# A change to a kernel

A Trainium2 kernel in raw Bass. Each change is traced through the code before it is run; then its result is given, and at the end why.

## The inputs

From the reference program:

~~~python
D_MODEL = 1024
BATCH = 1
SEQ = 512
DEPTH = 2
PLE_DIM = 256
HEAD_DIM = 64
SB_WIDTH = D_MODEL // 4
SB_HEADS = SB_WIDTH // HEAD_DIM
MLA_WIDTH = D_MODEL // 2
MLA_HEADS = MLA_WIDTH // HEAD_DIM
MLA_NOPE_DIM = 64
MLA_ROPE_DIM = 32
MLA_V_DIM = HEAD_DIM
MLA_Q_RANK = 384
MLA_KV_RANK = 256
CONV_WIDTH = D_MODEL // 4
CONV_K = 3
MIX_WIDTH = SB_WIDTH + MLA_WIDTH + CONV_WIDTH
IN_SIZES = (SB_WIDTH, SB_WIDTH, SB_WIDTH,
            MLA_Q_RANK, MLA_KV_RANK, MLA_ROPE_DIM,
            CONV_WIDTH, CONV_WIDTH, CONV_WIDTH)
IN_WIDTH = sum(IN_SIZES)
D_FF = 2816
Q_BLOCK = 128
ROPE_BASE = 10000.0
EPS = 1e-6
NEG_INF = -1e30
N_HEADS_A = 12
N_KV_A = 4
IDX_HEADS = 8
IDX_DIM = 64
IDX_ROPE_DIM = 32
TOPK_MAX = 256
DIL_PATTERNS = ((128, 1), (512, 4), (2048, 16))
HEADS_PER_DIL = 4
N_MEM_HEADS = 4
MEM_TOKENS = 256
D_FF_2 = ((8 * D_MODEL // 3 + 255) // 256) * 256
BLK = 128
ROPE_THETA = 10000.0
NEG = -1e30
A_IN = sum(A_SIZES)
B_IN = sum(B_SIZES)
def setup_inputs(seed=0):
    out = dict(first_inputs(seed))
    for name, value in second_inputs(seed + 1).items():
        if name != "x":
            out[name + "_2"] = value
    return out
def setup_inputs(seed=0):
    import zlib
    import numpy as np
    out = dict(_drawn_inputs(seed))
    spreads = {}
    factors = {'g_mla_q': 6.565,
     'g_mla_kv': 4.512,
     'g_ple_pre': 3.488,
     'l0_norm_mix_2': 7.922,
     'l0_norm_mem_2': 8.0,
     'l0_norm_ffn_2': 7.766,
     'l1_norm_mix_2': 8.0,
     'l1_norm_mem_2': 22.373,
     'l1_norm_ffn_2': 21.551}
    for name, (base, spread) in spreads.items():
        noise = np.random.default_rng([zlib.crc32(name.encode()), seed]).standard_normal(out[name].shape)
        drawn = base * np.exp(spread * noise) if base else spread * noise
        out[name] = __import__('jax').numpy.asarray(drawn.astype(out[name].dtype))
    for name, factor in factors.items():
        out[name] = (out[name] * factor).astype(out[name].dtype)
    return out
~~~

## The kernel

This version passes the check below. Parts that the changes do not touch are left out, as marked.

~~~python
from contextlib import ExitStack, contextmanager
import numpy as np
import concourse.bass as bass
from concourse import mybir
P = 128
D, S, DEPTH = 1024, 512, 2
KD = D // P
QB = S // P
PLE = 256
HD = 64
FF = 2816
KF = FF // P
QR, KVR = 384, 256
KQ, KKV = QR // P, KVR // P
MH, NOPE, ROPE = 8, 64, 32
MQ = NOPE + ROPE
SBH = 4
# ... lines 18 to 24 left out
TAKEN = -3e38
# ... lines 26 to 31 left out
IN_A, IN_DSA, IN_DIL = 18, 18, 20
# ... lines 33 to 35 left out
V_MQ, V_MKV, V_CONV = 64, 67, 69
# ... lines 37 to 40 left out
C_ID, C_TRI, C_ONEN, C_PMLA, C_PFULL, C_PIDX = range(0, 6 * P, P)
NC_F = 6 * P
# ... lines 43 to 53 left out
class Counts:
# ... lines 55 to 63 left out
    def full(self, s, k=1):
        self.items[s.name] = self.items.get(s.name, 0) + k
        return self._value(s) + self.credit.get(s.name, 0)
    def room(self, s, k=1):
        self.items[s.name] = self.items.get(s.name, 0) + k
        return self._value(s)
    def now(self, s):
        return self._value(s) + self.credit.get(s.name, 0)
    @contextmanager
    def loop(self, n):
        self.calls += 1
        key = (str(self.e.engine), self.calls)
        self.e.nop(nofuse=True)
        with self.e.Fori(0, n) as i:
            before = dict(self.items)
            self.loops.append((i, self.trips.get(key, {})))
            yield i
            self.loops.pop()
        per = {s: v - before.get(s, 0) for s, v in self.items.items()}
        self.trips[key] = per
        for s, v in per.items():
            self.items[s] = before.get(s, 0) + n * v
def program(nc, A, trips):
# ... lines 87 to 93 left out
    def sb(name, shape, dt=F32, offset=None):
# ... lines 95 to 97 left out
    KB = 1024
    X = sb("X", [P, KD, S])
    HHo, HLo = region(16 * KB), region(16 * KB)
    HH = sb("HH", [P, KD, S], F32R, offset=HHo)
# ... lines 102 to 104 left out
    RY = sb("RY", [P, S])
    YSS = sb("YSS", [P, S])
# ... lines 107 to 109 left out
    T = sb("T", [P, 2, S], offset=To)
    MRAW = sb("MRAW", [P, NM], offset=To)
    Yo = region(16 * KB)
    Y = sb("Y", [P, KD, S], offset=Yo)
    GS, US = Y[:, 0:2], Y[:, 2:4]
    cf = sb("cf", [P, NC_F])
# ... lines 116 to 119 left out
    tabM = sb("tabM", [P, 2, S])
# ... lines 121 to 124 left out
    WIT = sb("WIT", [P, QB, IDXH])
# ... lines 126 to 132 left out
    PROJ = sb("PROJ", [P, 20, S], offset=ar)
    QM = sb("QM", [P, MH, S], offset=ar + 40 * KB)
# ... lines 135 to 138 left out
    CH = sb("CH", [P, KQ + KKV, S], F32R, offset=ar + 56 * KB)
    CL = sb("CL", [P, KQ + KKV, S], F32R, offset=ar + 66 * KB)
# ... lines 141 to 157 left out
    PRT = {"mla": sb("PRTa", [P, 4 * S], offset=SQo)}
# ... lines 159 to 167 left out
    PA, PB, PC, PD = (ctx.enter_context(nc.psum_tensor(f"ps{x}", [P, 2, S], F32)) for x in "ABCD")
    MS_Y, MS_X = PD[:, 0], PD[:, 1]
    credit = {}
    def sem(name, start=0):
        credit[name] = start
        return ctx.enter_context(nc.semaphore(name))
# ... lines 174 to 194 left out
    pj_done = sem("pj_done", 2)
    vt_ready, vt_done = sem("vt_ready"), sem("vt_done", 2)
    z_ready, zl_ready, zsp_ready, e_ready, w_ready = map(sem, ("z_ready", "zl_ready", "zsp_ready", "e_ready", "w_ready"))
    sbo_ready = sem("sbo_ready")
    cv_ready = sem("cv_ready")
# ... lines 200 to 210 stand in the diff
    p_in, p_ready = sem("p_in"), sem("p_ready")
    em_done = sem("em_done")
    mem_in, late_in = sem("mem_in"), sem("late_in")
# ... lines 214 to 216 left out
    saved = {k: nc.dram_tensor(f"table_{k}", (P, 2, S), F32, kind="Internal").ap() for k in "FI"}
    ident, tri, onen = cf[:, C_ID:C_ID + P], cf[:, C_TRI:C_TRI + P], cf[:, C_ONEN:C_ONEN + P]
    W_AT = DEPTH * NV
# ... lines 220 to 225 stand in the diff
                for h in (2 * c, 2 * c + 1):
                    n = (b + 1) * P
                    q = QM[0:MQ, h, b * P:(b + 1) * P]
                    yield h, q, [(PROJ[0:MQ, h, 0:n], mb[:, M_CAUSAL:M_CAUSAL + P], b * P, 0, n)], \
                        [VTM[:, j, h * HD:(h + 1) * HD] for j in range(b + 1)], slice(b * P, (b + 1) * P)
    def dsa_rows():
        for c in range(6):
            for b in range(QB):
                for half in range(2):
# ... lines 235 to 237 left out
                    yield 2 * c + half, PROJ[r, c, b * P:(b + 1) * P], \
                        [(PROJ[r, 6 + c // 3, 0:n], SEL[b][:, :], 0, 0, n)], \
# ... lines 240 to 272 left out
    def score_bank(which, i):
        if which == "dil":
            return (PA, PB)[i % 2][:, :, :].rearrange("p a n -> p (a n)")
        return (PA, PB)[i % 4 // 2][:, i % 2]
# ... lines 277 to 289 left out
    def groups(blocks):
        return [(g, min(4, blocks - g)) for g in range(0, blocks, 4)]
    def pairs_of(which):
# ... lines 293 to 300 stand in the diff
            return [(PROJ[:, c], P, tabF, C_PFULL) for c in range(8)]
        return [(PROJ[:, 6 * g + c], P, tabF, C_PFULL) for g in range(3) for c in range(4)]
    def v_list(which):
        if which == "sb":
            return [([PROJ[:, C_SV + c, b * P:(b + 1) * P] for b in range(QB)], VT[:, 0, :, c * P:(c + 1) * P]) for c in range(2)]
        if which == "mla":
            return [([PROJ[:, C_SV + c, b * P:(b + 1) * P] for b in range(QB)], VTM[:, :, c * P:(c + 1) * P]) for c in range(4)]
        if which == "dsa":
            return [([PROJ[:, 8 + c, b * P:(b + 1) * P] for b in range(QB)], VT[:, 0, :, c * P:(c + 1) * P]) for c in range(2)]
        if which in ("mem_dsa", "mem_dil"):
            return [([KVM[:, 2 + c, b * P:(b + 1) * P] for b in range(MB)], VMEM[which[4:]][:, :, c * P:(c + 1) * P]) for c in range(2)]
        out = [([PROJ[:, 4 + c, b * P:(b + 1) * P] for b in range(QB)], VT[:, 0, :, c * P:(c + 1) * P]) for c in range(2)]
        for g in (1, 2):
            out += [([PROJ[:, 6 * g + 4 + c, b::QB] for b in range(QB)], VT[:, g, :, c * P:(c + 1) * P]) for c in range(2)]
        return out
    em_bank = lambda m: (PA, PB)[m // 2 % 2][:, m % 2]
    gate_bank = lambda m: (PA[:, 0], PA[:, 1], PC[:, 0])[m % 3]
# ... lines 318 to 320 left out
    SB_UNITS = [(h, b) for h in range(SBH) for b in reversed(range(QB))]
# ... lines 322 to 326 left out
    def _(sp):
        n = Counts(sp, credit, trips)
        turn = 0
# ... lines 330 to 368 left out
    def _(pool):
# ... lines 370 to 372 left out
        turn = 0
        def split(j, tiles):
            w = tiles * P
            pool.wait_ge(landed[j], n.full(landed[j], 16))
            pool.tensor_tensor(WH[j][:, 0:w], raw[j][:, 0:w], zero[:, 0:1].broadcast_to([P, w]), ALU.subtract).then_inc(w_hi, 1)
            pool.wait_ge(w_hi, n.full(w_hi))
            pool.tensor_tensor(WL[j][:, 0:w], raw[j][:, 0:w], WH[j][:, 0:w], ALU.subtract).then_inc(w_split, 1)
        def ring(pieces, tiles=TILES):
# ... lines 381 to 384 left out
        def rounds(pieces, tiles=TILES):
# ... lines 386 to 423 left out
    def _(pe):
# ... lines 425 to 431 left out
        def piece(slot, out, hi, lo, tiles, start=True, stop=True, cols=(0, P), first_tile=0, done=piece_used):
# ... lines 433 to 484 left out
        def whole(out, slot=None):
            slot = next_slot() if slot is None else slot
            pe.wait_ge(w_split, n.full(w_split))
            piece(slot, out, HH, HL, KD)
        def mean_square_x():
            pe.wait_ge(xsum_ready, n.full(xsum_ready))
            pe.matmul(MS_X, onen, Y[:, 0], start=True, stop=True).then_inc(xms_ready, 1)
        def ffn(normed=True, embedding=False):
# ... lines 493 to 504 left out
            def gate_and_up(m):
                pe.wait_ge(gu_free, n.room(gu_free))
# ... lines 507 to 512 left out
            pe.wait_ge(gu_free, n.room(gu_free, 2))
# ... lines 514 to 516 left out
            with n.loop(2):
                for m in range(4):
                    output_room(normed)
                    for q, tiles in enumerate(DOWN):
                        pe.wait_ge(hid_ready, hid + 8 * q + tiles)
# ... lines 522 to 537 left out
        def output_room(normed):
            if normed:
                pe.wait_ge(out_free, n.room(out_free))
            else:
                pe.wait_ge(x_ready, n.full(x_ready) - 2)
        def mean_square_y():
            pe.wait_ge(yss_step, n.full(yss_step, KD - 2))
            pe.matmul(MS_Y, onen, YSS[:], start=True, stop=False)
            pe.wait_ge(ysq_ready, n.full(ysq_ready, KD))
            pe.matmul(MS_Y, onen, SQ[:, 1], start=False, stop=True).then_inc(ms_ready, 1)
        def squares(k, width=S, out=MS_X, some=None):
            for i in some or range(k):
                pe.wait_ge(sq_ready, n.full(sq_ready))
                pe.matmul(out[:, 0:width], onen, SQ[:, i % 2, 0:width],
                          start=i == 0, stop=i == k - 1).then_inc(sq_used, 1)
        def project_mix():
            first_four([mix_bank(p) for p in range(4)])
            whole(mix_bank(4), RING)
# ... lines 556 to 565 stand in the diff
            pe.wait_ge(em_done, n.now(em_done))
            for g in range(2, KD):
                if g >= 4:
                    pe.wait_ge(pj_done, n.now(pj_done) + g - 1)
# ... lines 570 to 593 stand in the diff
                h, b = SB_UNITS[u]
                pe.wait_ge(zsp_ready, n.full(zsp_ready))
                for k in range(b, QB):
                    o = sb_bank(b)[:, (k - b) * P:]
# ... lines 598 to 605 left out
                                   start=b == 0, stop=b == QB - 1, skip_group_check=True)
                mm.then_inc(sbo_ready, 1)
            def latent_head(m):
# ... lines 609 to 622 stand in the diff
                if u % 2 == 1 and u // 2 < MH:
# ... lines 624 to 629 stand in the diff
            n.full(w_ready, len(SB_UNITS))
        def turn(which):
            pe.wait_ge(vt_done, n.now(vt_done))
            pe.wait_ge(pt_done, n.now(pt_done))
            rotate(rope_list(which))
        def rotate(ropes):
            for v, (src, rows, tab, perm) in enumerate(ropes):
                pe.wait_ge(rot_done, n.room(rot_done))
                pe.matmul(PC[0:rows, v % 2], cf[0:rows, perm:perm + rows], src[0:rows], start=True, stop=True).then_inc(rot_ready, 1)
        def attend(which):
            pairs = pairs_of(which)
# ... lines 641 to 647 stand in the diff
                if j >= ahead:
                    pe.wait_ge(p_exp, exp_base + 2 * (j - ahead) + 2)
                last = len(pairs[j][0][2]) - 1
                for s in range(last + 1):
                    for x, (h, q, segs, values, cols) in enumerate(pairs[j]):
                        qa, key, mask, at_mask, at_key, w = (q, *segs[s]) if q is not None else segs[s]
                        mm = pe.matmul(score_bank(which, 2 * j + x)[:, at_key:at_key + w], qa, key, start=at_key % S == 0,
                                       stop=mask is None, skip_group_check=True)
                for x, (h, q, segs, values, cols) in enumerate(pairs[j]):
                    for seg in segs:
                        mask, at_mask = seg[-4], seg[-3]
                        if mask is not None:
# ... lines 660 to 662 left out
            def turn_pair(j):
# ... lines 664 to 666 left out
                for g, m in groups(len(blocks)):
                    pe.wait_ge(pt_done, n.room(pt_done))
                    for b in range(m):
                        t = pe.transpose(PC[:, turns % 2, b * P:(b + 1) * P], blocks[g + b], ident)
                    t.then_inc(pt_ready, 1)
# ... lines 672 to 677 stand in the diff
                pe.wait_ge(pt_done, turned_base + weighed)
                blocks = len(pairs[j][0][3])
                for b in range(blocks):
                    for x, (h, q, segs, values, cols) in enumerate(pairs[j]):
# ... lines 682 to 693 left out
            n.full(ol_ready, len(pairs) // 4)
        def out_projection(which, normed=True):
            pe.wait_ge(ol_ready, n.now(ol_ready))
            pe.wait_ge(pt_done, n.now(pt_done))
# ... lines 698 to 706 left out
        def next_piece(p, between=None):
            pe.wait_ge(pj_done, n.room(pj_done))
# ... lines 709 to 714 left out
        def project_dsa():
# ... lines 716 to 724 left out
            def weights_and_logits():
                pe.wait_ge(rot_done, n.now(rot_done))
                pe.wait_ge(vt_done, n.room(vt_done))
                for b in range(QB):
                    t = pe.transpose(PC[:, 0, b * P:(b + 1) * P], PROJ[:, 15, b * P:(b + 1) * P], ident)
                t.then_inc(vt_ready, 1)
# ... lines 731 to 736 left out
            ropes = rope_list("idx")
# ... lines 738 to 751 left out
            pe.wait_ge(lr_ready, n.now(lr_ready))
        def project_dil():
# ... lines 754 to 757 left out
            ropes = rope_list("dil")
            for p in range(2, IN_DIL):
                next_piece(p)
                g, c = p // 6, p % 6
                if g < 3 and c >= 4:
                    rotate(ropes[4 * g + 2 * (c - 4):4 * g + 2 * (c - 4) + 2])
                if p in (4, 5, 18, 19):
                    memory_squares((4, 5, 18, 19).index(p))
        def memory_heads():
            pe.wait_ge(ch_ready, n.full(ch_ready, KD))
            pe.wait_ge(cl_ready, n.full(cl_ready, KD))
            for c in range(4):
                pe.wait_ge(pj_done, n.room(pj_done))
                pe.wait_ge(w_split, n.full(w_split))
                piece(next_slot(), PA[:, c % 2, 0:MEM], NH, NL, KD)
        pe.wait_ge(cf_in, 16)
        with n.loop(DEPTH):
# ... lines 775 to 788 stand in the diff
            n.full(x_ready, 2 * KD)
            project_gates()
            mean_square_y()
            n.full(x_ready, KD)
        for kind in ("dsa", "dil"):
            if kind == "dsa":
                project_dsa()
                memory_heads()
                turn("dsa")
                to_tokens("mem_dsa")
                to_tokens("dsa")
# ... lines 800 to 811 left out
            else:
                pe.wait_ge(ol_ready, n.now(ol_ready))
                pe.wait_ge(pt_done, n.now(pt_done))
# ... lines 815 to 823 left out
    def _(act):
        n = Counts(act, credit, trips)
        def load(dst, src, s):
            act.dma_start(dst, src).then_inc(s, 16)
        act.sem_inc(out_free, 2)
        act.sem_inc(vt_done, 2)
# ... lines 830 to 840 left out
        def rstd(src, out, size, ready, extra=0.0, w=S):
            act.activation(out[:, 0:w], src[:, 0:w], ACT.Ln, scale=-1.0 / size, bias=epsc[:, 0:1]).then_inc(act_step, 1)
            act.wait_ge(act_step, n.full(act_step))
            act.activation(out[:, 0:w], out[:, 0:w], ACT.Exp, scale=-0.5, bias=0.0 if not extra else lnsc[:, 0:1]).then_inc(ready, 1)
        def embed(m):
            done = piece_used if m % 4 == 3 else part_done
            act.wait_ge(done, n.full(done))
            act.activation(PROJ[:, m], em_bank(m), ACT.Copy).then_inc(em_done, 1)
        def pre_norm(gain, first=False, embedding=False):
            for k in range(KD):
# ... lines 851 to 854 left out
                if gain is not None:
                    act.activation(HH[:, k], X[:, k], ACT.Copy, scale=gain(k)).then_inc(hh_ready, 1)
# ... lines 857 to 869 left out
        def squares(chunks, bank, size, out, extra=0.0, w=S):
            for k, c in enumerate(chunks):
                act.wait_ge(sq_used, n.room(sq_used))
                act.activation(SQ[:, k % 2, 0:w], c, ACT.Square).then_inc(sq_ready, 1)
            act.wait_ge(sq_used, n.now(sq_used))
            rstd(bank, out, size, rc_ready, extra, w)
        def ffn(normed=True, layer=None):
            tables_for(ACT.Silu)
            with n.loop(KF // 2) as i:
                for j in range(2):
# ... lines 880 to 883 left out
                    act.activation(HIDH[:, bass.ds(2 * i + j, 1)].rearrange("p a n -> p (a n)"), US[:, j], ACT.Copy).then_inc(hidh_ready, 1)
# ... lines 885 to 887 left out
            if layer is not None:
# ... lines 889 to 891 left out
                act.activation(PH[:], PRAW[:], ACT.Copy).then_inc(p_ready, 1)
# ... lines 893 to 897 left out
            if layer is not None:
                act.wait_ge(tab_ok, n.now(tab_ok))
# ... lines 900 to 906 left out
        def outputs(pieces, tabs=()):
            if tabs:
                tables_for(ACT.Sin)
            for m in range(KD):
# ... lines 911 to 913 left out
                act.activation(SQ[:, m % 2], PC[:, m % 2], ACT.Square).then_inc(ysq_ready, 1)
                act.activation(Y[:, m], PC[:, m % 2], ACT.Copy).then_inc(out_free, 1)
# ... lines 916 to 922 left out
        def to_tokens(which):
            for v, (src, dst) in enumerate(v_list(which)):
                act.wait_ge(vt_ready, n.full(vt_ready))
                bank = PC[:, v % 2, 0:len(src) * P].rearrange("p (b c) -> p b c", c=P)
                act.activation(dst, bank, ACT.Copy).then_inc(vt_done, 1)
        def stick_breaking():
# ... lines 929 to 939 left out
            def weight(u):
                h, b = SB_UNITS[u]
                act.wait_ge(e_ready, n.full(e_ready))
                if u >= QB and u % QB == 0:
                    act.wait_ge(sbo_ready, n.full(sbo_ready))
                act.activation(SBW[:, sb_at(b):sb_at(b) + sb_w(b)], sb_bank(b), ACT.Exp).then_inc(w_ready, 1)
            sp_base = n.now(zsp_ready)
# ... lines 947 to 954 stand in the diff
                act.activation(HH[:, c], PD[:, c], ACT.Copy).then_inc(oh_ready, 1)
        def attend(which):
            pairs = pairs_of(which)
            ahead, late = ahead_of(which)
            used_base, turns = n.now(pv_done), 0
            def exponentials(j):
                for x, row in enumerate(pairs[j]):
# ... lines 962 to 966 left out
            def copy_turned(j):
# ... lines 968 to 971 left out
                for g, m in groups(pair_blocks(pairs[j])):
                    at = j % slots * 2 * row_at(which) + g * P
                    act.wait_ge(pt_ready, n.full(pt_ready))
                    act.activation(PRT[which][:, at:at + m * P], PC[:, turns % 2, 0:m * P], ACT.Copy).then_inc(pt_done, 1)
                    turns += 1
            for j in range(len(pairs) + late + 1):
# ... lines 978 to 981 left out
                if j - late > 0 and (j - late) % 4 == 0:
                    c = (j - late - 1) // 4
                    act.wait_ge(pv_done, used_base + j - late)
                    act.activation(OH[which][:, O_AT[which] + c], PD[:, c % 2], ACT.Copy).then_inc(oh_ready, 1)
# ... lines 986 to 988 left out
        pre_norm(lambda k: w_col(W_FIRST + k), first=True)
        with n.loop(DEPTH) as layer:
            act.wait_ge(vec_ok, n.full(vec_ok))
# ... lines 992 to 1009 stand in the diff
            ffn(layer=layer)
            residual(lambda k: v_col(V_PRE_PLE + k), embedding=True)
            n.full(piece_used, KD)
            tables_for(ACT.Sigmoid)
            for m in range(KD):
                act.wait_ge(pj_done, n.full(pj_done))
                act.nop(nofuse=True)
                act.activation(T[:, m % 2], T[:, m % 2], ACT.Sigmoid).then_inc(sg_ready, 1)
# ... lines 1018 to 1022 left out
            residual(lambda k: v_col(V_NEXT + k))
        for kind in ("dsa", "dil"):
# ... lines 1025 to 1032 left out
            for k in range(KD):
                act.activation(NH[:, k], NRAW[:, k], ACT.Copy, scale=w_col((W_MEM0 if kind == "dsa" else W_MEM1) + k)).then_inc(ch_ready, 1)
            if kind == "dsa":
                act.wait_ge(vt_ready, n.full(vt_ready))
                act.activation(WIT[:], PC[:, 0].rearrange("p (b c) -> p b c", c=P)[:, :, 0:IDXH],
                               ACT.Copy, scale=float(IDXH ** -0.5 * HD ** -0.5)).then_inc(vt_done, 1)
                for i, (b, h) in enumerate(LOGITS):
                    w = (b + 1) * P
                    act.wait_ge(lg_ready, n.full(lg_ready))
                    act.wait_ge(lr_used, n.room(lr_used))
                    act.activation(T[:, i % 2, 0:w], PB[:, i % 2, 0:w], ACT.Relu).then_inc(lr_ready, 1)
            to_tokens("mem_" + kind)
            to_tokens(kind)
            for which in ("mem_dsa", "dsa") if kind == "dsa" else ("dil", "mem_dil"):
                attend(which)
            n.full(piece_used, KD if kind == "dsa" else KD // 2)
            pre_norm(lambda k: w_col((W_FFN0 if kind == "dsa" else W_FFN1) + k))
            ffn(False)
            pre_norm((lambda k: w_col(W_MIX1 + k)) if kind == "dsa" else None)
# ... lines 1052 to 1058 stand in the diff
        def step(ins):
            ins.then_inc(dve_step, 1)
            dve.wait_ge(dve_step, n.full(dve_step))
        def low_part(k, gain):
            dve.wait_ge(hh_ready, n.full(hh_ready))
            dve.scalar_tensor_tensor(out=HL[:, k], in0=X[:, k], scalar=gain(k), in1=HH[:, k],
                                     op0=ALU.mult, op1=ALU.subtract).then_inc(hl_ready, 1)
            n.full(hl_ready)
        def residual(post, gain):
            dve.wait_ge(ry_ready, n.full(ry_ready))
            for k in range(KD):
                if k > 0:
                    dve.wait_ge(x_ready, n.now(x_ready))
                dve.scalar_tensor_tensor(out=MS_X, in0=Y[:, k], scalar=v_col(post + k), in1=MS_Y,
                                         op0=ALU.mult, op1=ALU.mult).then_inc(dve_step, 1)
# ... lines 1074 to 1076 left out
                dve.wait_ge(dve_step, n.now(dve_step))
                dve.tensor_tensor(X[:, k], X[:, k], MS_X, ALU.add).then_inc(x_ready, 1)
# ... lines 1079 to 1086 left out
        def plain_residual(per, gain):
            def sum_square(k):
# ... lines 1089 to 1091 left out
                if k > 1:
                    dve.wait_ge(dve_step, n.now(dve_step))
                ins = dve.tensor_tensor(Y[:, 0], Y[:, 0], Y[:, k], ALU.add)
                if k < KD - 1:
                    ins.then_inc(dve_step, 1)
                    n.full(dve_step)
                else:
                    ins.then_inc(xsum_ready, 1)
# ... lines 1100 to 1103 left out
            for m in range(KD):
# ... lines 1105 to 1108 left out
                dve.tensor_tensor(X[:, m], X[:, m], PC[:, m % 2], ALU.add).then_inc(x_ready, 1)
# ... lines 1110 to 1113 left out
        def add_squares(m):
            dve.wait_ge(ysq_ready, n.full(ysq_ready, 2 if m == 1 else 1))
            dve.tensor_tensor(YSS[:], SQ[:, 0] if m == 1 else YSS[:], SQ[:, m % 2], ALU.add).then_inc(yss_step, 1)
            dve.wait_ge(yss_step, n.full(yss_step))
        def ffn(normed=True, embedding=False):
            dve.wait_ge(rs_ready, n.full(rs_ready))
            def hidden(m, at):
                j = m % 2
                dve.wait_ge(piece_used, n.full(piece_used))
                dve.tensor_tensor(GS[:, j], gate_bank(m), RS[:], ALU.mult).then_inc(gs_ready, 1)
                dve.wait_ge(piece_used, n.full(piece_used))
                dve.tensor_tensor(US[:, j], up_bank(m), RS[:], ALU.mult).then_inc(gu_free, 1)
                dve.wait_ge(gu_free, n.full(gu_free))
                dve.wait_ge(sg_ready, n.full(sg_ready))
                dve.tensor_tensor(US[:, j], US[:, j], GS[:, j], ALU.mult).then_inc(hf_ready, 1)
                dve.wait_ge(hidh_ready, n.full(hidh_ready))
                dve.tensor_tensor(HIDL[:, at].rearrange("p a n -> p (a n)"), US[:, j],
                                  HIDH[:, at].rearrange("p a n -> p (a n)"), ALU.subtract).then_inc(hid_ready, 1)
# ... lines 1132 to 1136 left out
            if embedding:
                dve.wait_ge(p_ready, n.full(p_ready))
                dve.tensor_tensor(PL[:], PRAW[:], PH[:], ALU.subtract).then_inc(p_ready, 1)
                n.full(p_ready)
            if normed:
# ... lines 1142 to 1145 left out
                outputs(((1, newF), (2, newI)) if embedding else ((0, tabM),))
        def outputs(tabs=()):
            for m in range(1, KD - 1):
                if m <= 2 * len(tabs):
                    inv, tab = tabs[(m - 1) // 2]
                    angle(inv, tab, (m - 1) % 2)
                add_squares(m)
# ... lines 1153 to 1170 stand in the diff
                dve.wait_ge(zl_ready, n.full(zl_ready))
                if u >= QB and u % QB == 0:
                    dve.wait_ge(e_ready, e_base + u)
# ... lines 1174 to 1190 stand in the diff
        def low_of(src, c, which="mla"):
            dve.wait_ge(oh_ready, n.full(oh_ready))
            dve.tensor_tensor(OL[which][:, c], src, OH[which][:, c], ALU.subtract).then_inc(ol_ready, 1)
        def convolution_step(c, k):
            b, g, h = PROJ[:, C_CONV + c], PROJ[:, C_CONV + 2 + c], PROJ[:, C_CONV + 4 + c]
            y = T[:, c]
            tap = lambda k: v_col(V_CONV + 2 * k + c)
            if k > 0:
                dve.wait_ge(dve_step, n.now(dve_step))
            if k == 0:
                ins = dve.tensor_tensor(g, g, h, ALU.mult)
            elif k == 1:
                ins = dve.tensor_scalar(y, g, tap(2), None, ALU.mult)
            elif k == 2:
                ins = dve.scalar_tensor_tensor(out=y[:, 1:], in0=g[:, :S - 1], scalar=tap(1), in1=y[:, 1:], op0=ALU.mult, op1=ALU.add)
            elif k == 3:
                ins = dve.scalar_tensor_tensor(out=y[:, 2:], in0=g[:, :S - 2], scalar=tap(0), in1=y[:, 2:], op0=ALU.mult, op1=ALU.add)
            else:
                dve.tensor_tensor(y, y, b, ALU.mult).then_inc(cv_ready, 1)
# ... lines 1210 to 1238 stand in the diff
            done = 0
            def some_of_selection():
                nonlocal done
# ... lines 1242 to 1244 left out
            def peak(j):
# ... lines 1246 to 1252 left out
                else:
                    dve.tensor_reduce(stat[:, at:at + 2, 0:1], (PA, PB)[j % 2][:, :, 0:w], AX.X, ALU.max,
                                      negate=True).then_inc(nm_ready, 2)
            def normalize(j):
# ... lines 1257 to 1259 left out
                for x, row in enumerate(pairs[j]):
                    p = probs(which, 2 * j + x)[:, 0:row_width(row)]
                    dve.tensor_scalar(p, p, stat[:, at + x, 2:3], None, ALU.mult).then_inc(p_norm, 1)
# ... lines 1263 to 1274 left out
        def take(kind, p):
            m = CHUNKS[kind][p]
            dve.wait_ge(piece_used, n.full(piece_used))
            dve.scalar_tensor_tensor(out=PROJ[:, m], in0=mix_bank(p) if kind == "dsa" or p < 2 else PA[:, p % 2],
                                     scalar=HD ** -0.5 if m in QUERIES[kind] else 1.0, in1=RS[:],
                                     op0=ALU.mult, op1=ALU.mult).then_inc(pj_done, 1)
            n.full(pj_done)
        def memory_low(kind):
            for k in range(KD):
                dve.wait_ge(ch_ready, n.full(ch_ready))
                dve.scalar_tensor_tensor(out=NL[:, k], in0=NRAW[:, k], scalar=w_col((W_MEM0 if kind == "dsa" else W_MEM1) + k),
                                         in1=NH[:, k], op0=ALU.mult, op1=ALU.subtract).then_inc(cl_ready, 1)
        def take_memory(c):
            if c == 0:
                dve.wait_ge(rc_ready, n.full(rc_ready))
            dve.wait_ge(piece_used, n.full(piece_used))
            dve.tensor_tensor(KVM[:, c], PA[:, c % 2, 0:MEM], YSS[:, 0:MEM], ALU.mult).then_inc(pj_done, 1)
            n.full(pj_done)
        def logit(i):
# ... lines 1294 to 1296 left out
            if h == 0:
                ins = dve.tensor_scalar(score[b][:], T[:, i % 2, 0:w], WIT[:, b, h:h + 1], None, ALU.mult)
            else:
                ins = dve.scalar_tensor_tensor(out=score[b][:], in0=T[:, i % 2, 0:w], scalar=WIT[:, b, h:h + 1],
                                               in1=score[b][:], op0=ALU.mult, op1=ALU.add)
            ins.then_inc(lr_used, 1)
            dve.wait_ge(lr_used, n.full(lr_used))
# ... lines 1304 to 1308 left out
        def half_round(k):
            for b in range(1, QB):
                if k % 2 == 0:
                    ins = dve.max(top8[:, b], score[b][:])
                else:
                    ins = dve.match_replace(score[b][:], top8[:, b], score[b][:], TAKEN)
                ins.then_inc(dve_step, 1)
            dve.wait_ge(dve_step, n.full(dve_step, QB - 1))
        def selection():
            for b in range(1, QB):
                dve.tensor_scalar(SEL[b][:], score[b][:], TAKEN / 2, NEG, ALU.is_gt, ALU.mult).then_inc(sel_ready, 1)
# ... lines 1320 to 1339 left out
        for ins in (dve.memset(lnsc[:], float(np.log(MQ ** -0.5))),
                    dve.tensor_copy(mb[:], MRAW[:]), dve.tensor_copy(identb[:], ident)):
            ins.then_inc(dve_step, 1)
            n.full(dve_step)
        dve.wait_ge(dve_step, n.now(dve_step))
        with n.loop(DEPTH) as layer:
            dve.wait_ge(hl_ready, n.now(hl_ready))
            dve.nop(nofuse=True)
            dve.tensor_scalar(VL[:, 0:16], VALL[:, bass.ds(layer * NV, 16)], 0.5, None, ALU.mult)
            dve.tensor_scalar(VL[:, 16:], VALL[:, bass.ds(layer * NV + 16, NV - 16)], 1.0, None, ALU.mult).then_inc(vec_ok, 1)
            dve.wait_ge(vec_ok, n.full(vec_ok))
            ffn()
            dve.wait_ge(tab_ok, n.full(tab_ok, 2))
# ... lines 1353 to 1362 stand in the diff
            residual(V_POST_MIX, lambda k: v_col(V_PRE2 + k))
            ffn(embedding=True)
            n.full(tab_ok, 4)
            residual(V_POST2, lambda k: v_col(V_PRE_PLE + k))
# ... lines 1367 to 1370 left out
            for m in range(KD):
                dve.wait_ge(piece_used, n.full(piece_used))
                dve.nop(nofuse=True)
                dve.tensor_tensor(T[:, m % 2], PC[:, m] if m < 2 else PA[:, m % 2], RS[:], ALU.mult).then_inc(pj_done, 1)
                n.full(pj_done)
# ... lines 1376 to 1379 left out
                dve.tensor_tensor(Y[:, m], T[:, m % 2], PROJ[:, m], ALU.mult).then_inc(yb_ready, 1)
            n.full(ysq_ready)
            residual(V_POST_PLE, lambda k: v_col(V_NEXT + k))
        for kind in ("dsa", "dil"):
            dve.wait_ge(rs_ready, n.full(rs_ready))
            if kind == "dsa":
# ... lines 1386 to 1388 left out
                ropes = rope_list("idx")
# ... lines 1390 to 1412 left out
            else:
# ... lines 1414 to 1417 left out
                ropes = rope_list("dil")
# ... lines 1419 to 1432 left out
        for k in range(KD):
            dve.scalar_tensor_tensor(out=Y[:, k], in0=X[:, k], scalar=w_col(W_FINAL + k), in1=RS[:],
                                     op0=ALU.mult, op1=ALU.mult).then_inc(yb_ready, 1)
def constants():
    cf = np.zeros((P, NC_F), np.float32)
# ... lines 1438 to 1451 left out
    q, key = k[:, None], k[None, :]
# ... lines 1453 to 1459 left out
def tiles(w, m, width=P):
    return w[:, m * P:m * P + width].reshape(-1, P, width).transpose(1, 0, 2)
def weight_stream(a):
    out = np.zeros((PIECES, P, TILES, P), np.float32)
    at = 0
    def put(*parts):
        nonlocal at
        t = 0
        for w in parts:
            out[at, :, t:t + w.shape[1], :w.shape[2]] = w
            t += w.shape[1]
        at += 1
    def ffn(gate, up, down):
        for m in range(KF):
            put(tiles(gate, m))
            put(tiles(up, m))
        for m in range(KD):
            t = tiles(down, m)
            for q in range(3):
                put(t[:, 8 * q:8 * q + DOWN[q]])
    for l in range(DEPTH):
        ffn(a["w1_gate"][l], a["w1_up"][l], a["w1_down"][l])
# ... lines 1482 to 1496 stand in the diff
            q[:, :, :MQ] = uq[:, h * MQ:(h + 1) * MQ].reshape(KQ, P, MQ).transpose(1, 0, 2)
            put(q, tiles(ukv, h))
        for m in range(KD):
            put(tiles(a["w_out"][l], m))
        ffn(a["w2_gate"][l], a["w2_up"][l], a["w2_down"][l])
        for m in range(0, KD, 4):
            put(*[tiles(a["w_ple_proj"][l], m + i) for i in range(4)])
        for m in range(KD):
            put(tiles(a["w_ple_gate"][l], m))
# ... lines 1506 to 1509 left out
    for m in range(10, 14):
        put(tiles(w, m))
# ... lines 1512 to 1548 left out
def lay_out(a):
    chunks = lambda x: np.ascontiguousarray(x.T.reshape(-1, P, x.shape[0]).transpose(1, 0, 2))
    cf, inv, masks, band = constants()
# ... lines 1552 to 1565 left out
    for _ in range(2):
# ... lines 1567 to 1571 left out
~~~

## The check

Each version is built for the chip and then run in the instruction-level simulator with its race detector on. The run must end, and the outputs must be finite and agree with the reference within bounds. A version can fail by a data race, a semaphore race, a deadlock, NaN or inf, wrong values, a read of memory that it has not written, or a refusal by the build. The simulator fills memory that was never written with NaN and refuses most reads of bytes that still belong to an earlier tile.

## Change 1, to the kernel above

~~~diff
--- before.py
+++ after.py
@@ -200,11 +200,10 @@
     oh_ready, ol_ready = sem("oh_ready"), sem("ol_ready")
     ch_ready, cl_ready = sem("ch_ready"), sem("cl_ready")
     rc_ready = sem("rc_ready")
-    mla_done = sem("mla_done", 1)
+    mla_done = sem("mla_done")
     rot_ready, rot_done = sem("rot_ready"), sem("rot_done", 2)
     s_ready, nm_ready, p_exp, p_norm, pt_ready, pv_done = map(sem, ("s_ready", "nm_ready", "p_exp", "p_norm", "pt_ready", "pv_done"))
     pt_done = sem("pt_done", 2)
-    key_shared = sem("key_shared")
     part_done = sem("part_done")
     lg_ready, lr_ready, lr_used = sem("lg_ready"), sem("lr_ready"), sem("lr_used", 2)
     sel_ready = sem("sel_ready")
@@ -220,6 +219,8 @@
     w_col = lambda c: VALL[:, W_AT + c:W_AT + c + 1]
     v_col = lambda c: VL[:, c:c + 1]
     C_CONV, C_SQ, C_SK, C_SV, C_CQ, C_KR = 0, 8, 10, 12, 14, 19
+    MIX_CHUNKS = [C_CQ + i for i in range(6)] + [C_CONV + i for i in range(6)] + [C_SV, C_SV + 1, C_SQ, C_SK, C_SQ + 1, C_SK + 1]
+    SB_V_AT, TURNED_AT = 15, 9
     def mla_rows():
         for c in range(MH // 2):
             for b in range(QB):
@@ -293,8 +294,8 @@
         rows = RAN[which]()
         return [rows[i:i + 2] for i in range(0, len(rows), 2)]
     def rope_list(which):
-        if which == "mla":
-            return [(PROJ[:, C_KR], P, tabM, C_PMLA)] + [(QM[:, h], MQ, tabM, C_PMLA) for h in range(MH)]
+        if which == "key":
+            return [(PROJ[:, C_KR], P, tabM, C_PMLA)]
         if which == "idx":
             return [(PROJ[:, c], P, tabI, C_PIDX) for c in range(10, 15)]
         if which == "dsa":
@@ -556,10 +557,17 @@
             mean_square_x()
             whole(mix_bank(5), RING + 1)
             n.room(pj_done, 6)
-            with n.loop((IN_A - 6) // 4):
-                for p in range(4):
-                    pe.wait_ge(pj_done, n.room(pj_done))
-                    whole(PA[:, p % 2])
+            for p in range(6, IN_A):
+                pe.wait_ge(pj_done, n.room(pj_done))
+                whole(PA[:, p % 2])
+                if p == 7:
+                    squares(KQ, out=MS_Y)
+                if p == 8:
+                    squares(KKV, out=MS_X)
+                    rotate(rope_list("key"))
+                if p == SB_V_AT:
+                    pe.wait_ge(rot_done, n.now(rot_done))
+                    to_tokens("sb")
         def project_gates():
             first_pair((PC[:, 0], PC[:, 1]))
             mean_square_x()
@@ -570,24 +578,26 @@
                 whole(PA[:, g % 2], RING + g - 2 if g < 4 else None)
             n.room(pj_done, KD)
         def to_tokens(which):
-            pe.wait_ge(pj_done, n.now(pj_done))
-            pe.wait_ge(rot_done, n.now(rot_done))
-            pe.wait_ge(pt_done, n.now(pt_done))
+            if which != "sb":
+                pe.wait_ge(pj_done, n.now(pj_done))
+                pe.wait_ge(rot_done, n.now(rot_done))
+                pe.wait_ge(pt_done, n.now(pt_done))
             for v, (src, dst) in enumerate(v_list(which)):
                 pe.wait_ge(vt_done, n.room(vt_done))
                 bank = PC[:, v % 2]
                 for b, s in enumerate(src):
                     t = pe.transpose(bank[:, b * P:(b + 1) * P], s, ident)
                 t.then_inc(vt_ready, 1)
-        def latent_norm():
-            squares(KQ, out=PB[:, 0])
-            squares(KKV, out=PB[:, 1])
         def stick_breaking_and_latent_heads():
             def z(u):
                 h, b = SB_UNITS[u]
                 r = slice(64 * (h % 2), 64 * (h % 2) + 64)
                 if u >= QB:
                     pe.wait_ge(w_ready, w_base + u - QB + 1)
+                elif u == 0:
+                    pe.wait_ge(pj_done, n.now(pj_done) - 2)
+                elif u == 2:
+                    pe.wait_ge(pj_done, n.now(pj_done))
                 pe.matmul(sb_bank(b), PROJ[r, C_SK + h // 2, b * P:(b + 1) * P], PROJ[r, C_SQ + h // 2, b * P:S], start=True, stop=False)
                 pe.matmul(sb_bank(b)[:, 0:P], identb[:], mb[:, M_STRICT:M_STRICT + P], start=False, stop=True).then_inc(z_ready, 1)
             def r(u):
@@ -609,14 +619,24 @@
                 if m == 0:
                     pe.wait_ge(ch_ready, n.full(ch_ready, KQ + KKV))
                     pe.wait_ge(cl_ready, n.full(cl_ready, KQ + KKV))
-                pe.wait_ge(mla_done, n.room(mla_done))
+                else:
+                    pe.wait_ge(rot_done, n.now(rot_done))
+                if m % 2 == 0:
+                    pe.wait_ge(vt_done, n.now(vt_done))
                 pe.wait_ge(w_split, n.full(w_split))
                 slot = next_slot()
                 piece(slot, PC[0:MQ, 0], CH, CL, KQ, cols=(0, MQ), done=None)
                 piece(slot, PC[:, 1], CH[:, KQ:], CL[:, KQ:], KKV, first_tile=KQ)
+            def turn_latent_head(m):
+                pe.wait_ge(mla_done, n.full(mla_done))
+                n.room(rot_done)
+                pe.matmul(PC[0:MQ, 0], cf[0:MQ, C_PMLA:C_PMLA + MQ], QM[0:MQ, m], start=True, stop=True).then_inc(rot_ready, 1)
+                if m % 2 == 1:
+                    n.room(vt_done)
+                    for b, src in enumerate(v_list("mla")[m // 2][0]):
+                        t = pe.transpose(PC[:, 1, b * P:(b + 1) * P], src, ident)
+                    t.then_inc(vt_ready, 1)
             w_base = n.now(w_ready)
-            pe.wait_ge(rc_ready, n.full(rc_ready, 2))
-            pe.wait_ge(vt_done, n.now(vt_done))
             for u in range(len(SB_UNITS) + LATE):
                 if u < len(SB_UNITS):
                     z(u)
@@ -624,6 +644,8 @@
                     latent_head(u // 2)
                 if u >= LATE:
                     r(u - LATE)
+                if u >= 2 and u % 2 == 0:
+                    turn_latent_head(u // 2 - 1)
                 if u >= LATE + 1 and (u - LATE) % QB == 0:
                     pv((u - LATE) // QB - 1)
             pv(SBH - 1)
@@ -641,7 +663,6 @@
             ahead, late = ahead_of(which)
             pe.wait_ge(rot_done, n.now(rot_done))
             pe.wait_ge(vt_done, n.now(vt_done))
-            pe.wait_ge(ol_ready, n.now(ol_ready))
             exp_base, out_base, turned_base = n.now(p_exp), n.now(ol_ready), n.now(pt_done)
             turns, weighed = 0, 0
             def scores(j):
@@ -672,6 +693,8 @@
                     turns += 1
             def weigh(j):
                 nonlocal weighed
+                if j == 0:
+                    pe.wait_ge(ol_ready, out_base)
                 if j % 4 == 0 and j >= 8:
                     pe.wait_ge(ol_ready, out_base + j // 4 - 1)
                 weighed += len(groups(pair_blocks(pairs[j])))
@@ -775,14 +798,8 @@
             ffn()
             n.full(x_ready, KD)
             project_mix()
-            to_tokens("sb")
-            latent_norm()
             stick_breaking_and_latent_heads()
             n.full(ol_ready, 4)
-            pe.wait_ge(mla_done, n.now(mla_done))
-            turn("mla")
-            to_tokens("mla")
-            pe.wait_ge(key_shared, n.full(key_shared))
             attend("mla")
             out_projection("mla")
             ffn(embedding=True)
@@ -947,8 +964,16 @@
             for u in range(len(SB_UNITS) + LATE):
                 if u < len(SB_UNITS):
                     log1p(u)
+                if u == 2:
+                    act.wait_ge(pj_done, n.now(pj_done))
+                    for c in range(2):
+                        act.wait_ge(cv_ready, n.full(cv_ready))
+                        act.activation(HH[:, 6 + c], T[:, c], ACT.Copy).then_inc(oh_ready, 1)
                 if u >= LATE:
                     weight(u - LATE)
+                if u >= 4 and u % 4 == 0:
+                    act.wait_ge(vt_ready, n.full(vt_ready))
+                    act.activation(v_list("mla")[u // 4 - 1][1], PC[:, 1].rearrange("p (b c) -> p b c", c=P), ACT.Copy).then_inc(vt_done, 1)
             n.full(zsp_ready, len(SB_UNITS))
             act.wait_ge(sbo_ready, n.full(sbo_ready))
             for c in range(2):
@@ -992,18 +1017,15 @@
             ffn()
             residual(lambda k: v_col(V_PRE_MIX + k))
             n.full(piece_used, IN_A)
-            act.wait_ge(pj_done, n.full(pj_done, IN_A))
-            to_tokens("sb")
-            squares([PROJ[:, C_CQ + c] for c in range(KQ)], PB[:, 0], QR, RY, extra=1.0)
-            squares([PROJ[:, C_CQ + KQ + c] for c in range(KKV)], PB[:, 1], KVR, YSS)
+            act.wait_ge(pj_done, n.full(pj_done, 6))
+            squares([PROJ[:, C_CQ + c] for c in range(KQ)], MS_Y, QR, RY, extra=1.0)
+            squares([PROJ[:, C_CQ + KQ + c] for c in range(KKV)], MS_X, KVR, YSS)
             for c in range(KQ + KKV):
                 act.activation(CH[:, c], PROJ[:, C_CQ + c], ACT.Copy, scale=v_col(V_MQ + c)).then_inc(ch_ready, 1)
-            for c in range(2):
-                act.wait_ge(cv_ready, n.full(cv_ready))
-                act.activation(HH[:, 6 + c], T[:, c], ACT.Copy).then_inc(oh_ready, 1)
+            to_tokens("sb")
+            n.full(pj_done, IN_A - 6)
             stick_breaking()
             n.full(piece_used, MH)
-            to_tokens("mla")
             attend("mla")
             outputs(1)
             residual(lambda k: v_col(V_PRE2 + k))
@@ -1052,7 +1074,7 @@
     @block.vector
     def _(dve):
         n = Counts(dve, credit, trips)
-        for s in (pj_done, mla_done, rot_done, lr_used):
+        for s in (pj_done, rot_done, lr_used):
             dve.sem_inc(s, credit[s.name])
         dve.sem_inc(sq_used, 2)
         dve.sem_inc(pt_done, 2)
@@ -1153,18 +1175,24 @@
             n.full(ysq_ready)
         def project_mix():
             def chunk(p):
-                c = C_CONV + p if p < 6 else C_SQ + p - 6
+                c = MIX_CHUNKS[p]
                 dve.wait_ge(piece_used, n.full(piece_used))
                 dve.scalar_tensor_tensor(out=PROJ[:, c], in0=mix_bank(p), scalar=HD ** -0.5 if C_SQ <= c < C_SK else 1.0, in1=RS[:],
                                          op0=ALU.mult, op1=ALU.mult).then_inc(pj_done, 1)
                 n.full(pj_done)
-            for p in range(6):
+            step_at = 0
+            for p in range(IN_A):
                 chunk(p)
-            dve.wait_ge(pj_done, n.now(pj_done))
-            for p in range(6, IN_A):
-                chunk(p)
-                if p < 16:
-                    convolution_step((p - 6) // 5, (p - 6) % 5)
+                if p == TURNED_AT:
+                    turn(rope_list("key"))
+                if p >= 10 and p - 10 < KQ + KKV:
+                    latent_low(p - 10)
+                if p == 12:
+                    dve.wait_ge(pj_done, n.now(pj_done))
+                if p >= 12:
+                    for _ in range(1 if p < 14 else 2):
+                        convolution_step(step_at // 5, step_at % 5)
+                        step_at += 1
         def stick_breaking_and_latent_heads():
             def softplus(u):
                 h, b = SB_UNITS[u]
@@ -1174,17 +1202,26 @@
                 dve.scalar_tensor_tensor(out=SBL[:, sb_at(b):sb_at(b) + sb_w(b)], in0=sb_bank(b), scalar=0.0,
                                          in1=SBE[:, u % 3, 0:sb_w(b)], op0=ALU.max, op1=ALU.add).then_inc(zsp_ready, 1)
             def latent_head(m):
+                if m == 0:
+                    dve.wait_ge(rc_ready, n.full(rc_ready, 2))
                 dve.wait_ge(piece_used, n.full(piece_used))
+                dve.tensor_copy(PROJ[NOPE:MQ, m], PROJ[NOPE:MQ, C_KR])
                 dve.tensor_tensor(QM[0:MQ, m], PC[0:MQ, 0], RY[0:MQ], ALU.mult)
                 dve.tensor_tensor(PROJ[0:NOPE, m], PC[0:NOPE, 1], YSS[0:NOPE], ALU.mult)
                 dve.tensor_tensor(PROJ[64 * (m % 2):64 * (m % 2) + HD, C_SV + m // 2], PC[NOPE:P, 1], YSS[NOPE:P],
                                   ALU.mult).then_inc(mla_done, 1)
                 n.full(mla_done)
             e_base = n.now(e_ready)
-            for u in range(len(SB_UNITS)):
-                softplus(u)
+            for u in range(len(SB_UNITS) + 1):
+                if u < len(SB_UNITS):
+                    softplus(u)
+                if u == 2:
+                    for c in range(2):
+                        low_of(T[:, c], 6 + c)
                 if u % 2 == 1:
                     latent_head(u // 2)
+                elif u >= 2:
+                    turn([(QM[:, u // 2 - 1], MQ, tabM, C_PMLA)], 0)
             n.full(e_ready, len(SB_UNITS))
             for c in range(2):
                 low_of(PD[:, c], c)
@@ -1210,29 +1247,19 @@
                 return
             ins.then_inc(dve_step, 1)
             n.full(dve_step)
-        def turn(ropes):
+        def turn(ropes, bank=None):
             for v, (src, rows, tab, perm) in enumerate(ropes):
                 dve.wait_ge(rot_ready, n.full(rot_ready))
-                j = v % 2
+                j = v % 2 if bank is None else bank
                 dve.tensor_tensor(PC[0:rows, j], PC[0:rows, j], tab[0:rows, 1], ALU.mult).then_inc(dve_step, 1)
                 n.full(dve_step)
                 step(dve.tensor_tensor(src[0:rows], src[0:rows], tab[0:rows, 0], ALU.mult))
                 dve.tensor_tensor(src[0:rows], src[0:rows], PC[0:rows, j], ALU.add).then_inc(rot_done, 1)
                 n.full(rot_done)
-        def latent_norm():
-            dve.wait_ge(rc_ready, n.full(rc_ready, 2))
-            for c in range(KQ + KKV):
-                dve.wait_ge(ch_ready, n.full(ch_ready))
-                dve.scalar_tensor_tensor(out=CL[:, c], in0=PROJ[:, C_CQ + c], scalar=v_col(V_MQ + c), in1=CH[:, c],
-                                         op0=ALU.mult, op1=ALU.subtract).then_inc(cl_ready, 1)
-            for c in range(2):
-                low_of(T[:, c], 6 + c)
-        def share_key():
-            dve.wait_ge(rot_done, n.now(rot_done))
-            dve.wait_ge(mla_done, n.now(mla_done))
-            for h in range(MH):
-                ins = dve.tensor_copy(PROJ[NOPE:MQ, h], PROJ[NOPE:MQ, C_KR])
-            ins.then_inc(key_shared, 1)
+        def latent_low(c):
+            dve.wait_ge(ch_ready, n.full(ch_ready))
+            dve.scalar_tensor_tensor(out=CL[:, c], in0=PROJ[:, C_CQ + c], scalar=v_col(V_MQ + c), in1=CH[:, c],
+                                     op0=ALU.mult, op1=ALU.subtract).then_inc(cl_ready, 1)
         def attend(which, half_rounds=0):
             pairs = pairs_of(which)
             ahead, late = ahead_of(which)
@@ -1353,10 +1380,7 @@
             residual(V_POST1, lambda k: v_col(V_PRE_MIX + k))
             dve.wait_ge(rs_ready, n.full(rs_ready))
             project_mix()
-            latent_norm()
             stick_breaking_and_latent_heads()
-            turn(rope_list("mla"))
-            share_key()
             attend("mla")
             n.full(piece_used, KD)
             outputs()
@@ -1482,15 +1506,15 @@
         w = a["w_in"][l]
         kv = 768 + QR + KVR
         cv = kv + ROPE
-        for m in range(6):
-            put(tiles(w[:, cv:], m))
-        for m in range(6):
-            put(tiles(w, m))
         for m in range(5):
             put(tiles(w[:, 768:], m))
         t = np.zeros((P, TILES, P), np.float32)
         t[:, :, NOPE:MQ] = tiles(w[:, kv:], 0, ROPE)
         put(t)
+        for m in range(6):
+            put(tiles(w[:, cv:], m))
+        for m in (4, 5, 0, 2, 1, 3):
+            put(tiles(w, m))
         uq, ukv = a["w_mla_uq"][l], a["w_mla_ukv"][l]
         for h in range(MH):
             q = np.zeros((P, KQ, P), np.float32)
~~~

### Trace

1. The diff, hunk by hunk:
   - `mla_done` loses its credit of 1, and `key_shared` goes.
   - `MIX_CHUNKS`, `SB_V_AT = 15` and `TURNED_AT = 9` are new.
   - `rope_list` has "key" instead of "mla".
   - PE `project_mix` is unrolled, with the latent squares into PD, the key rotation into PC[0], and the sb transposes inside it.
   - `to_tokens("sb")` drops its three waits.
   - `z(u)` gains pj_done waits, and `latent_head` waits on rot_done/vt_done.
   - `turn_latent_head` is new: PC[0] rotation, PC[1] transposes.
   - `attend` moves its ol_ready wait into `weigh(0)`.
   - ACT copies T to HH at u == 2 and VTM at every fourth u.
   - DVE interleaves key turn, `latent_low`, convolution, the shared key copy and head turns.
   - `weight_stream` is reordered.

2. Chunk order against weights. p 0..5 go to PROJ chunks 14..19, fed by five `768:` tiles and the key tile. p 6..11 go to 0..5, fed by the six `cv` tiles. p 12..17 go to 12, 13, 8, 10, 9, 11, fed by tiles 4, 5, 0, 2, 1, 3, which are v, v, q0, k0, q1, k1. The scale applies to chunks 8 and 9 only. This matches.

3. Are the latent squares safe in PD? ACT waits for six pj_done, and each chunk used RS, so the earlier read of MS_X for RS is finished. PE reaches `squares(KQ, out=MS_Y)` at p = 7 and KKV at p = 8, the order in which ACT makes them. Later, pv writes PD only after w_ready, which ACT issues after its rstd, whose Ln completion it awaited through act_step. Closed.

4. Key rotation. At p = 8 PE has waited for pj_done 9, with credit 2, so chunks 0..6 are written, including 19. DVE turns it after chunk 9, and PE's `whole(9)` comes after the rotation but needs only chunks 0..7. No cycle there. At p = 15 the wait is 16, so chunks 0..13 are complete, which covers both sb V chunks (p = 12, 13) for the transposes. `rot_done` is awaited before PC[0] is reused.

5. Convolution. Steps are 1+1+2+2+2+2 = 10 for p = 12..17, exactly two channels of five. The inputs, p 6..11, are covered by `dve.wait_ge(pj_done, n.now(pj_done))` at p = 12. T goes to HH[6+c] only after ACT waits for all pj_done, so PE has finished reading HH. Closed.

6. First z units. `n.now(pj_done) - 2` is 18, so with credit 2 sixteen chunks are present: q0 and k0 are p = 14 and 15. Units 0 and 1 are b = 3 and 2; their banks are in left-out lines. From u = 2 everything is awaited.

7. Latent head buffers. Head m writes PC[0] and PC[1]. `turn_latent_head(m)` waits for mla_done m+1 (no credit now), so DVE has read both. Head m+1 waits for `rot_done`, and even heads also wait for `vt_done`. The banks are guarded. The cost is that PE's next head now depends on DVE's turn of the previous one, so the engine orders need a trial.

8. The value of LATE is in left-out lines. The kept guard `if u % 2 == 1 and u // 2 < MH` can be false for an odd u only at u = 17 or more. The loop is `range(len(SB_UNITS) + LATE)` with 16 units, so that guard does something only for LATE of at least 2. The new `turn_latent_head(u // 2 - 1)` has no upper guard and would reach head 8 at u = 18, so a sensible build has LATE of at most 2. The value 2 fits both; it remains an inference.

9. Run the three engines with LATE = 2, early trips.
   - PE u = 1: z(1), latent_head(0). PE u = 2: z(2), r(0), turn_latent_head(0), which waits for mla_done 1, met by DVE at u = 1.
   - DVE u = 2: softplus(2), two low_of, turn(head 0). ACT at u = 2 gives oh_ready after log1p(2). All met.
   - PE u = 3: z(3), latent_head(1) after the turn of head 0, r(1). DVE u = 3: softplus(3), latent_head(1).
   - PE u = 4: z(4) after weight(0), r(2), then turn_latent_head(1) after mla_done 2, raising rot_ready for head 1. Still moving.

10. DVE u = 4 begins with softplus(4). The printed lines are `if u >= QB and u % QB == 0: dve.wait_ge(e_ready, e_base + u)`. This asks for four e_ready increments in this pass, one per unit by the counts `n.full(e_ready)` in weight and `n.full(e_ready, len(SB_UNITS))` on DVE. Their producer is r(u), which consumes zsp_ready and writes sb_bank before weight's Exp. So softplus(4) needs r(0)..r(3).

11. Where is r(3)? PE issues `r(u - LATE)` at u = 5. In that trip PE first does z(5), which needs weight(1), available from r(1). Then comes `latent_head(2)`: the else branch `pe.wait_ge(rot_done, n.now(rot_done))` includes the rotation of head 1. Its increment comes from DVE's `turn([(QM[:, u // 2 - 1], ...)], 0)` at u = 4, which stands after softplus(4) in the same in-order stream.

12. Can something else release it? The full count is required: `now` includes the credit of 2, so no slack is left. ACT cannot raise rot_done or e_ready. The cycle is PE latent_head(2) waits for DVE turn(head 1), behind DVE softplus(4), which waits for PE r(3), behind latent_head(2). Before the change, head 2 needed of DVE only mla_done of head 1, which DVE raised at u = 3, so the cycle was absent.

13. With LATE = 1, r(3) would fall in PE u = 4, ahead of the blocked head, and the cycle would vanish. The guard in step 8 would then be idle, which makes this the less likely value.

14. Remaining places. `attend` without its early ol_ready wait: scores use PA and PB, and PD is written only from weigh(0), which waits for out_base. VTM is now written while CH, CL and the sb buffers are alive; its address is left out, so no overlap can be shown. PROJ[C_SV + 2] and above overwrite latent chunks 14 and 15 only after cl_ready was met at head 0.

15. Weighing. Data flow, chunk order and bank guards hold where printed. The wait cycle at unit 4 is independent of timing if LATE is 2, and it precedes any wrong output. The forecast is a hang in the first layer's stick-breaking loop, with the residual doubt on the left-out constant.

Verdict before the run: it deadlocks (chance of passing: 14 in 100).

### Result

The version deadlocked.

~~~text
DeadlockException: Deadlock detected!
simulate(): machine quiescent with 8 timeline(s) still parked — deadlock:
  Core 0: PE waits for DVE, DVE waits for PE.
  The program has branches, so an instruction said to be still to come may never run.
  Core 0: PE is stuck at I-4047 (RegisterAlu, just before kernel.py:436): rot_done (Sem158) is 4 and must be >= 5. DVE I-13239 (TensorTensor, kernel.py:1257) adds 1 on each pass of its loop, and DVE is stuck in that loop at I-13393; 33 more instructions would add to it.
  Core 0: DVE is stuck at I-13393 (TensorScalarPtr, kernel.py:1202): e_ready (Sem147) is 3 and must be >= 4. PE I-3988 (Matmult, kernel.py:608) adds 1 on each pass of its loop, and PE is stuck in that loop at I-4047; 15 more instructions would add to it.
  Core 0: PL is stuck at I-1531 (TensorTensor, kernel.py:378): w_landed0 (Sem100) is 352 and must be >= 368. SP I-150 (DMACopy, kernel.py:334) adds 16 on each pass of its loop, and SP is stuck in that loop at I-16137; 20 more instructions would add to it.
  Core 0: ACT is stuck at I-11069 (Activation, kernel.py:962): e_ready (Sem147) is 3 and must be >= 4. PE I-3988 (Matmult, kernel.py:608) adds 1 on each pass of its loop, and PE is stuck in that loop at I-4047; 15 more instructions would add to it.
  Core 0: SP is stuck at I-16137 (FusedRegOps, just before kernel.py:334): piece_used (Sem108) is 96 and must be >= 97. PE I-2443 (Matmult, kernel.py:446) adds 1 on 
~~~

## Trying a fix

Step 12 found it. `rot_done` 4 of 5 is `latent_head(2)` lacking head 1's turn; `e_ready` 3 of 4 is `softplus(4)` lacking `r(3)`. The repair can issue `r(u - LATE)` before `latent_head` blocks; moving it keeps the bank waits intact.

~~~diff
--- before.py
+++ after.py
@@ -641,8 +641,8 @@
                 if u < len(SB_UNITS):
                     z(u)
+                if u >= LATE:
+                    r(u - LATE)
                 if u % 2 == 1 and u // 2 < MH:
                     latent_head(u // 2)
-                if u >= LATE:
-                    r(u - LATE)
                 if u >= 2 and u % 2 == 0:
                     turn_latent_head(u // 2 - 1)
~~~

With `r(3)` issued first, `softplus(4)` can pass and DVE reaches head 1's turn; units 8 and 12 follow the same order. `r` needs only an earlier `zsp_ready`, and no count or weight order changes. The remaining risk is what the hang hid: the address of `VTM` beside live buffers, and the later start of `attend("mla")` without its first `ol_ready` wait. A pass is likely. Chance of passing: 80 in 100.

The patched version passed the check.

The run confirms that the wait cycle is gone and that the doubts over `VTM` and `attend("mla")` hid no second fault in the simulator; the patched version was not run on a chip. The patch cures the fault by order alone, with every wait kept. It gives up one freedom: on odd units from 3 on, the latent head's matmuls now stand behind the `zsp_ready` wait of `r(u - LATE)`.

## Why change 1 failed

A wait on an in-order engine can be met only if its increment does not depend on work that stands behind that wait. The rule comes from the code's wait counts and from in-order engine queues. The Trainium skill's PSUM page calls the VectorE queue strict FIFO, and its page on debugging hangs names unsatisfiable waits as a cause.

Before the change, the turns of all heads came after the loop. Of DVE, a latent head after the first waited only for `mla_done` of the head before it, and every softplus ahead of that increment in DVE's stream needed no `r` call that PE had not already issued. A chip would hang as well (not run).

The trace in hindsight. The verdict before the run was right, and by the real cause. Steps 10 to 12 decided it, and they hold. Step 8 inferred LATE = 2 from a left-out constant. The first message settles it: with PE held in `latent_head(2)` of trip 5, `e_ready` at 3 shows that `r(0)` to `r(2)` ran by trip 4, so `r(3)` belongs to trip 5. That also removes the doubt in step 13. The line of `r` that raises `e_ready` is left out; the message gives a matmul at kernel.py:608 as the producer, which fits it. Step 14 left the `VTM` address open because its lines are left out; the patched version keeps that layout and passed.

To carry over. When work on two in-order engines is interleaved in one loop and a new wait is added on one of them, follow the awaited increment to its place in the other engine's stream, and check that nothing ahead of it waits, directly or through another engine, for work standing behind the new wait.
